# A change to a kernel

A Trainium2 kernel in Tile. Each change is traced through the code before it is run; then its result is given, and at the end why.

## The inputs

From the reference program:

~~~python
D_MODEL = 2048
BATCH = 1
SEQ = 512
DEPTH = 2
MEM_TOKENS = 256
EPS = 1e-6
ROPE_THETA = 10000.0
Q_BLOCK = 128
MLA_HEADS = D_MODEL // 256
QK_NOPE_DIM = 128
QK_ROPE_DIM = 64
QK_HEAD_DIM = QK_NOPE_DIM + QK_ROPE_DIM
V_HEAD_DIM = 128
Q_LORA_RANK = D_MODEL // 4
KV_LORA_RANK = D_MODEL // 8
MLA_WIDTH = MLA_HEADS * V_HEAD_DIM
CONV_WIDTH = D_MODEL // 4
CONV_K = 3
MEM_HEADS = 4
MEM_HEAD_DIM = D_MODEL // 16
MEM_WIDTH = MEM_HEADS * MEM_HEAD_DIM
MIX_WIDTH = MLA_WIDTH + CONV_WIDTH + MEM_WIDTH
IN_SPLITS = (Q_LORA_RANK, KV_LORA_RANK, QK_ROPE_DIM, CONV_WIDTH, CONV_WIDTH, CONV_WIDTH, MEM_WIDTH, MIX_WIDTH)
IN_COLS = Q_LORA_RANK + KV_LORA_RANK + QK_ROPE_DIM + 3 * CONV_WIDTH + MEM_WIDTH + MIX_WIDTH
kernel_name = "hybrid_mla_shortconv_memory_encoder"
_drawn_inputs = setup_inputs
def setup_inputs(seed: int = 0) -> dict:
    key = jax.random.key(seed)
    ks = jax.random.split(key, 16)
    f32 = jnp.float32
    def w(k, shape, fan_in):
        return jax.random.normal(k, shape, f32) * (fan_in ** -0.5)
    def gain(k, shape):
        return 1.0 + 0.02 * jax.random.normal(k, shape, f32)
    x = jax.random.normal(ks[0], (BATCH, SEQ, D_MODEL), f32)
    mem = jax.random.normal(ks[1], (BATCH, MEM_TOKENS, D_MODEL), f32)
    offset = jax.random.randint(ks[2], (BATCH, 1), 0, 4096, dtype=jnp.int32)
    positions = (offset + jnp.arange(SEQ, dtype=jnp.int32)[None, :]).astype(jnp.int32)
    return {
        "x": x,
        "mem": mem,
        "positions": positions,
        "pre_norm_g": gain(ks[3], (DEPTH, D_MODEL)),
        "w_in": w(ks[4], (DEPTH, D_MODEL, IN_COLS), D_MODEL),
        "q_norm_g": gain(ks[5], (DEPTH, Q_LORA_RANK)),
        "w_uq": w(ks[6], (DEPTH, Q_LORA_RANK, MLA_HEADS * QK_HEAD_DIM), Q_LORA_RANK),
        "kv_norm_g": gain(ks[7], (DEPTH, KV_LORA_RANK)),
        "w_ukv": w(ks[8], (DEPTH, KV_LORA_RANK, MLA_HEADS * (QK_NOPE_DIM + V_HEAD_DIM)), KV_LORA_RANK),
        "conv_w": w(ks[9], (DEPTH, CONV_K, CONV_WIDTH), CONV_K),
        "mem_norm_g": gain(ks[10], (DEPTH, D_MODEL)),
        "w_mk": w(ks[11], (DEPTH, D_MODEL, MEM_WIDTH), D_MODEL),
        "w_mv": w(ks[12], (DEPTH, D_MODEL, MEM_WIDTH), D_MODEL),
        "w_o": w(ks[13], (DEPTH, MIX_WIDTH, D_MODEL), MIX_WIDTH),
        "post_norm_g": gain(ks[14], (DEPTH, D_MODEL)),
    }
def setup_inputs(seed=0):
    import zlib
    import numpy as np
    out = dict(_drawn_inputs(seed))
    spreads = {}
    factors = {'q_norm_g': 8.0, 'kv_norm_g': 8.0, 'mem_norm_g': 8.0}
    for name, (base, spread) in spreads.items():
        noise = np.random.default_rng([zlib.crc32(name.encode()), seed]).standard_normal(out[name].shape)
        drawn = base * np.exp(spread * noise) if base else spread * noise
        out[name] = __import__('jax').numpy.asarray(drawn.astype(out[name].dtype))
    for name, factor in factors.items():
        out[name] = (out[name] * factor).astype(out[name].dtype)
    return out
~~~

## The kernel

This version passes the check below. Parts that the changes do not touch are left out, as marked.

~~~python
import concourse.bass as bass
import concourse.tile as tile
from concourse import mybir
from concourse.masks import make_identity
F32 = mybir.dt.float32
F32R = mybir.dt.float32r
I32 = mybir.dt.int32
AF = mybir.ActivationFunctionType
ALU = mybir.AluOpType
AX = mybir.AxisListType
P = 128
D = 2048
# ... lines 13 to 17 left out
NOPE = 128
# ... lines 19 to 26 left out
SC_MEM = 128 ** -0.5
# ... lines 28 to 34 left out
def inv_two_pi_parts(n, bits=12):
# ... lines 36 to 39 left out
    for _ in range(n):
# ... lines 41 to 52 left out
class Unit:
    def __init__(self, key, loads=(), more=None, plus=None, alloc=None, gain=None, keep=None, other=None):
        self.key = key
        self.loads = loads
        self.more = more
# ... lines 58 to 63 left out
class Program:
    def __init__(self, nc, raw, hi, lo, ahead=2, loads_ahead=6, more_ahead=5):
        self.nc = nc
        self.pools = raw, hi, lo
# ... lines 68 to 79 left out
    def add(self, fn, units=(), room=0.0, ahead=None):
        self.steps.append((list(units), fn, room, self.ahead if ahead is None else ahead))
    def defer(self, cost, fn):
        self.queue.append((cost, fn))
    def until(self, there):
        if not there():
            while not there():
                self.queue.pop(0)[1]()
            self.flush()
    def settle(self):
        while self.queue:
            self.queue.pop(0)[1]()
        self.flush()
    def run(self):
        nc = self.nc
        raw, hip, lop = self.pools
        seq = [u for us, *_ in self.steps for u in us]
# ... lines 97 to 101 left out
        after = {a: b for cs in users.values() for a, b in zip(cs, cs[1:])}
        first_more = [c for c, u in enumerate(seq) if u.more is not None and users[u.key][0] == c]
# ... lines 104 to 116 left out
                if u.loads:
                    t = raw.tile([P, 1024], F32, tag="raw", name=f"wr{len(tiles)}")
                    off = 0
                    for src in u.loads:
                        off = move(nc.sync, t, off, src)
                    tiles[u.key] = t[:, :off]
                if u.plus is not None:
                    t = raw.tile([P, 1024], F32, tag="raw", name=f"wr{len(tiles)}")
                    off = move(nc.sync, t, 0, u.plus)
                    tiles[at["load"]] = t[:, :off]
                    if u.keep is not None:
                        tiles[u.keep] = t[:, :off]
                at["load"] += 1
                if u.behind is not None:
                    u.behind()
        def more(c):
            u = seq[c]
            move(nc.gpsimd, tiles[u.key], 0, u.more, accum_op=ALU.add)
        self.load = load
        late = []
        def flush():
            while late:
# ... lines 139 to 145 stand in the diff
        def meet(key):
            if any(e[2:] == (key,) for e in late):
                flush()
        self.flush, self.later, self.meet = flush, later, meet
        def prep(upto):
            while at["prep"] < min(upto, len(seq)):
                c = at["prep"]
                load(c + 1)
                while first_more and first_more[0] <= c + self.more_ahead:
                    load(first_more[0] + 1)
                    more(first_more.pop(0))
                u = seq[c]
                src = tiles[u.key]
                if any(e[0] == u.key for e in late):
                    flush()
                if u.plus is not None:
                    nc.vector.tensor_tensor(src, src, tiles[c], op=ALU.add)
                if u.other is not None:
                    nc.vector.tensor_tensor(src, src, tiles[u.other], op=ALU.add)
                at["prep"] += 1
                n = src.shape[-1]
                if u.alloc is None:
                    hi = hip.tile([P, 1024], F32R, tag="wh", name=f"wh{c}")
                    lo = lop.tile([P, 1024], F32R, tag="wl", name=f"wl{c}")
                else:
                    hi, lo = u.alloc()
                outs[c] = (hi[:, :n], lo[:, :n])
                if u.gain is None:
                    nc.scalar.copy(hi[:, :n], src)
                    flush()
                    def rest(c=c, n=n, src=src, hi=hi, lo=lo):
                        nc.vector.tensor_tensor(lo[:, :n], src, hi[:, :n].bitcast(F32), op=ALU.subtract)
                        if c in after and seq[after[c]].more is not None:
                            more(after[c])
                    late.append((u.key, rest))
                    if not self.lag:
                        flush()
                else:
                    flush()
                    for k, g in enumerate(u.gain()):
                        h = slice(k * (n // 2), (k + 1) * (n // 2))
                        nc.scalar.activation(hi[:, h], src[:, h], AF.Copy, scale=g)
                        nc.vector.scalar_tensor_tensor(lo[:, h], src[:, h], g, hi[:, h].bitcast(F32),
                                                       op0=ALU.mult, op1=ALU.subtract)
# ... lines 190 to 192 left out
        for units, fn, room, ahead in self.steps:
            n = len(units)
            if n:
# ... lines 196 to 199 left out
                flush()
# ... lines 201 to 208 left out
        flush()
def encoder(tc, x, mem, positions, pre_norm_g, w_in, q_norm_g, w_uq, kv_norm_g, w_ukv, conv_w,
# ... lines 211 to 220 left out
    hi_p = pool("hi", bufs=3, reuse_waits="tile")
    lo_p = pool("lo", bufs=3, reuse_waits="tile")
    piece = pool("piece", bufs=PIECES, reuse_waits="tile")
    slabs = pool("slabs", bufs=SLABS, reuse_waits="tile")
    banks = pool("banks", bufs=8, space=bass.MemoryType.PSUM)
    dram = pool("dram", space=bass.MemoryType.DRAM)
    pr = Program(nc, raw_p, hi_p, lo_p)
    add = pr.add
    G = {}
    n_id = [0]
    def nm(s):
        n_id[0] += 1
        return f"{s}_{n_id[0]}"
    def bank(name="ps", dt=F32):
        return banks.tile([P, 512], dt, tag="bank", name=nm(name))
    def slab(name, dt=F32):
        return slabs.tile([P, D], dt, tag="slab", name=nm(name))
    def scrap(name, w=512, dt=F32):
        return piece.tile([P, 512], dt, tag="piece", name=nm(name))[:, :w]
    def small(w=1, tag="st"):
        return stat.tile([P, w], F32, tag=tag, name=nm(tag))
    def mm3(ps, a, b, first, last, **kw):
        (ah, al), (bh, bl) = a, b
        nc.tensor.matmul(ps, ah, bh, start=first, stop=False, **kw)
        nc.tensor.matmul(ps, ah, bl, start=False, stop=False, **kw)
        nc.tensor.matmul(ps, al, bh, start=False, stop=last, **kw)
# ... lines 247 to 255 stand in the diff
        r = small(w, "r")
        nc.gpsimd.tensor_tensor(r, ms, G["mhalf"][:, :w], op=ALU.pow)
        return r
    def row(t, src):
        nc.sync.dma_start(t, src.partition_broadcast(P))
    def setup():
        ident = scrap("ident", P)
        make_identity(nc, ident)
        identr = const.tile([P, P], F32R, name="identr")
        nc.vector.tensor_copy(identr, ident)
        mhalf = const.tile([P, 4], F32, name="mhalf")
        nc.gpsimd.memset(mhalf, -0.5)
        G.update(ident=identr.bitcast(F32), identr=identr, mhalf=mhalf, junk=const.tile([P, 512], mybir.dt.bfloat16, name="junk"))
        rows = scrap("rows", P)[:KT * 2 * depth + 18 * depth]
        n = KT * depth
        nc.scalar.dma_start(rows[:n], pre_norm_g.rearrange("l (k p) -> (l k) p", p=P))
        nc.scalar.dma_start(rows[n:2 * n], mem_norm_g.rearrange("l (k p) -> (l k) p", p=P))
        m = 2 * n + 12 * depth
        nc.scalar.dma_start(rows[2 * n:m], conv_w.rearrange("l k (c p) -> (l k c) p", p=P))
        nc.sync.dma_start(rows[m:m + 4 * depth], q_norm_g.rearrange("l (k p) -> (l k) p", p=P))
        nc.sync.dma_start(rows[m + 4 * depth:], kv_norm_g.rearrange("l (k p) -> (l k) p", p=P))
        G["rows"] = rows
# ... lines 278 to 282 left out
        ps = bank("cps")
# ... lines 284 to 298 left out
    def tables():
        n = NT * HALF
        v = {}
        def begin():
# ... lines 303 to 310 left out
            nc.vector.tensor_tensor(a2, ang, v["a1"].bitcast(F32), op=ALU.subtract)
            v["ti"] = scrap("rti", n, I32)
            nc.vector.memset(tot, 0.0)
        def term(hi, part):
            def g():
                a2, f, tot = (v["scr"][:, i, :] for i in (1, 3, 4))
                a = v["a1"].bitcast(F32) if hi else a2
                nc.vector.tensor_scalar_mul(v["ti"], a, part)
                nc.vector.scalar_tensor_tensor(f, a, part, v["ti"], op0=ALU.mult, op1=ALU.subtract)
                nc.vector.tensor_tensor(tot, tot, f, op=ALU.add)
            return g
        def wave(shift):
            def g():
# ... lines 324 to 331 left out
                nc.vector.tensor_scalar(f, f, MAGIC, None, op0=ALU.subtract)
                nc.vector.tensor_tensor(f, src, f, op=ALU.subtract)
# ... lines 334 to 345 left out
        for k in range(4, -1, -1):
            for hi in (False, True):
                pr.defer(0.8, term(hi, parts[k]))
# ... lines 349 to 351 left out
    class Left:
# ... lines 353 to 355 left out
        def split(self, name, p, src):
            t = self.ops[name, p] = slab(f"{name}{p}", F32R)
            c = src.shape[-1]
            hi, lo = (t[:, o:o + 1024].rearrange("p (k c) -> p k c", c=c) for o in (0, 1024))
            nc.scalar.copy(hi, src)
            pr.later(lambda: nc.vector.tensor_tensor(lo, src, hi.bitcast(F32), op=ALU.subtract), (name, p))
# ... lines 362 to 369 left out
    def combine(left, p, a11, a12, a21, a22):
        def put_off(fn, *args, **kw):
            def f():
                pr.flush()
# ... lines 374 to 377 left out
        put_off(nc.vector.tensor_tensor, a22, a22, a21, op=ALU.subtract)
        split("S1", a22)
        put_off(nc.vector.scalar_tensor_tensor, a22, a22, -1.0, a11, op0=ALU.mult, op1=ALU.subtract)
# ... lines 381 to 383 left out
        put_off(nc.vector.tensor_tensor, a21, a11, a21, op=ALU.subtract)
# ... lines 385 to 390 left out
    def group(left, key, w, block, slot, passes, final, hold=None, by_two=False):
        bk = {}
        apart = passes is HEAD or passes is FIRST
        def unit(q, c):
            def of(name, *loads, more=None, plus=None, alloc=None, **kw):
                return Unit((key, name, c), [block(h, j, c) for h, j in loads],
                            None if more is None else block(*more, c), None if plus is None else block(*plus, c), alloc,
# ... lines 398 to 404 left out
            if q == "P5":
                if passes is FIRST:
                    return of("T", (0, 0), more=(0, 1))
                return of("T", *([(0, 0)] if apart else []), plus=(0, 1))
            return {"P6": lambda: of("T", more=(1, 1)), "P4": lambda: of("T", more=(1, 0), alloc=hold),
# ... lines 410 to 412 left out
        def ended(q, tt):
            ps = bk[q][tt][:, :w]
            s = {(i, j): slot(i, j, tt) for i in range(2) for j in range(2)}
            if q == "P1":
                if apart:
                    nc.scalar.copy(s[1, 0], ps)
                elif passes is STEADY:
                    nc.scalar.copy(s[0, 0], ps)
# ... lines 421 to 423 left out
            elif q == "P2":
                if passes is SECOND or passes is FOUR:
                    nc.scalar.copy(s[0, 0], ps)
# ... lines 427 to 429 left out
            elif q == "P5":
                if apart:
                    plus(s[1, 1], s[1, 0], ps)
                else:
                    nc.scalar.copy(s[1, 1], ps)
            elif q == "P6":
                plus(s[1, 1], s[1, 1], ps)
                if passes is FOUR:
                    nc.vector.tensor_tensor(s[0, 1], bk["P3"][tt][:, :w], s[1, 1], op=ALU.subtract)
                    final(0, 1, tt)
            elif q == "P3" and passes is not FOUR:
                nc.vector.tensor_tensor(s[0, 1], ps, s[1, 1], op=ALU.subtract)
                final(0, 1, tt)
            elif q == "P7":
                nc.vector.scalar_tensor_tensor(s[1, 1], ps, -1.0, s[1, 1], op0=ALU.mult, op1=ALU.subtract)
# ... lines 445 to 447 left out
                else:
                    nc.scalar.copy(s[1, 0], ps)
# ... lines 450 to 459 left out
        def products(q, c, tt, ops):
            hi, lo = (a.rearrange("p (j c) -> p j c", j=2) for a in ops)
# ... lines 462 to 464 left out
            for j in range(2):
                mm3(bk[q][tt][:, :w], left.stationary(LEFT[q], 2 * c + j, tt), (hi[:, j, :], lo[:, j, :]),
                    c == 0 and j == 0 and not chained, c == 3 and j == 1, **({"skip_group_check": True} if chained else {}))
        def step(q, c):
            def f(*ops):
                if c == 0:
                    banks_for(q)
                for tt in range(2):
                    products(q, c, tt, ops[0])
                    if c == 3:
                        pr.flush()
# ... lines 476 to 485 left out
        def piece_of(q, tt, c):
            def f(*ops):
# ... lines 488 to 492 left out
                if c == 3:
                    pr.flush()
# ... lines 495 to 526 left out
    def transpose_rows(l, t, src, quarters=range(4), on=None):
# ... lines 528 to 531 left out
        for q in quarters:
# ... lines 533 to 535 left out
            if (on or (nc.vector if t < 2 else nc.scalar)) is nc.vector:
                nc.vector.tensor_tensor(hT[:, 4 * q:4 * q + 4, :], ps.rearrange("p (j c) -> p j c", j=4),
                                        g[:, 4 * q:4 * q + 4, :].broadcast_to([P, 4, P]), op=ALU.mult)
# ... lines 539 to 564 left out
    def projection(l):
# ... lines 566 to 570 left out
        C = {}
        def own(*names):
            def f():
                for n in names:
                    C[n] = slab(n).rearrange("p (t c) -> p t c", t=NT)
            return f
        def slot_of(a, b):
            return lambda i, j, tt: C[(a, b)[j]][:, 2 * i + tt, :]
        def fin_u(i, j, tt):
            t = 2 * i + tt
            key = "u", t
            C[key] = C.get(key, 0) + 1
            if C[key] == 2:
                nc.vector.tensor_tensor(C["gc"][:, t, :], C["gc"][:, t, :], C["xi"][:, t, :], op=ALU.mult)
        def fin_g(i, j, tt):
            t = 2 * i + tt
            key = "g", t
            C[key] = C.get(key, 0) + 1
            if j == 1:
                nc.scalar.activation(C["gg"][:, t, :], C["gg"][:, t, :], AF.Silu)
            if C[key] == 2:
                nc.vector.tensor_tensor(C["gb"][:, t, :], C["gb"][:, t, :], C["gg"][:, t, :], op=ALU.mult)
        def own_lat():
            two = [slab("lat") for _ in range(2)]
            C["lat"] = [two[t // 2][:, (t % 2) * 1024:(t % 2) * 1024 + 832] for t in range(NT)]
        lat = lambda i, j, tt: C["lat"][2 * i + tt][:, j * 416:(j + 1) * 416]
        skip = lambda i, j, tt: None
        L = G["left"]
        gs = [
            group(L, (l, 0), 512, block((O_GC, O_XI), 512), slot_of("gc", "xi"), HEAD if l else FIRST, fin_u,
                  by_two=l == 0),
            group(L, (l, 1), 512, block((O_GB, O_G + 1024), 512), slot_of("gb", "gg"), HEAD, fin_g),
            group(L, (l, 2), 512, block((O_G + 1536, O_QM), 512), slot_of("gm", "qm"), STEADY, skip),
            group(L, (l, 3), 416, block((0, 416), 416), lat, STEADY, skip),
            group(L, (l, 4), 512, block((O_G, O_G + 512), 512), slot_of("ga0", "ga1"), STEADY, skip),
        ]
        owns = [own("gc", "xi"), own("gb", "gg"), own("gm", "qm"), own_lat, own("ga0", "ga1")]
        return C, gs, owns
# ... lines 609 to 612 left out
    def mem_factor(t):
        def f():
            ssq = small(NT, "ssq4")
            for k in range(4):
                nc.scalar.activation(G["junk"], G[f"mraw{t}"][:, k * 512:(k + 1) * 512], AF.Square,
                                     accum_out=ssq[:, k:k + 1])
            tot = small(1, "tot2")
            nc.vector.tensor_reduce(tot, ssq, axis=AX.X, op=ALU.add)
            G[f"mr{t}"] = rsqrt_mean(tot, D)
        return f
    def mem_rows(t):
        def f():
            xt = G[f"mhs{t}"] = G.pop(f"mraw{t}")
            if t == 0:
                nc.scalar.activation(xt, xt, AF.Copy, scale=G[f"mr{t}"])
            else:
                for h in range(2):
                    cs = slice(h * 1024, (h + 1) * 1024)
                    nc.vector.tensor_scalar_mul(xt[:, cs], xt[:, cs], G[f"mr{t}"])
        return f
    def mem_turn(q):
        if q % 4 == 0:
            G.setdefault("mT", []).append((slab("mH", F32R), slab("mL", F32R)))
        ps = bank("mps")
        for j in range(2):
            for t in range(2):
                kt = 2 * q + j
# ... lines 640 to 648 stand in the diff
        t = slab(("mH", "mL")[i % 2], F32R)
        nc.gpsimd.dma_start(t, G["mTd"][i])
        if i % 2 == 0:
            G["mT half"] = t
        else:
            G.setdefault("mT", []).append((G.pop("mT half"), t))
    def mem_kt(kt, sl=slice(None)):
        return tuple(t.rearrange("p (k c) -> p k c", c=256)[:, kt % 8, sl] for t in G["mT"][kt // 8])
    def mem_steps(l):
        def unit(name, w, kp):
            return Unit((name, l, kp), [w[kp * 256:(kp + 1) * 256, :].rearrange("(a p) c -> p a c", p=P)],
                        gain=lambda: [G[f"gm_{l}"][:, 2 * kp + a:2 * kp + a + 1] for a in range(2)])
        def keys(kp):
            def f(wk):
                if kp == 0:
                    two = [bank("mk") for _ in range(2)]
                    G["mk"] = [two[i // 2][:, (i % 2) * MT:(i % 2 + 1) * MT] for i in range(4)]
                    G["mv"] = [bank("mv") for _ in range(2)]
                kh, kl = (a.rearrange("p (j c) -> p j c", j=2) for a in wk)
                for i in range(4):
                    for j in range(2):
                        mm3(G["mk"][i], (kh[:, j, i * P:(i + 1) * P], kl[:, j, i * P:(i + 1) * P]),
                            mem_kt(2 * kp + j), kp == 0 and j == 0 and i % 2 == 0, kp == 7 and j == 1,
                            skip_group_check=True)
                if kp == 7:
                    km = G["Km"] = slab("Km", F32R).rearrange("p (s i c) -> p s i c", s=2, i=4)
                    for i in range(4):
                        split_to(km[:, 0, i, :], km[:, 1, i, :], G["mk"][i])
            return f
        def values(kp):
            def f(wv):
                vh, vl = (a.rearrange("p (j c) -> p j c", j=2) for a in wv)
                for t in range(2):
                    for j in range(2):
                        mm3(G["mv"][t], mem_kt(2 * kp + j, slice(t * P, (t + 1) * P)), (vh[:, j, :], vl[:, j, :]),
                            kp == 0 and j == 0, kp == 7 and j == 1)
                if kp < 7:
                    return
                vm = G["Vm"] = slab("Vm", F32R).rearrange("p (s t c) -> p s t c", s=2, t=2)
                for t in range(2):
                    split_to(vm[:, 0, t, :], vm[:, 1, t, :], G["mv"][t])
                G.pop("mT")
                if l > 0:
                    for n in ("Km", "Vm"):
                        d = G[n + "d"] = dram.tile([P, D], F32, name=f"{n}d{l}")
                        nc.gpsimd.dma_start(d, G.pop(n).rearrange("p a b c -> p (a b c)").bitcast(F32))
            return f
        return [s for kp in range(8) for s in ((keys(kp), [unit("mk", w_mk[l], kp)], 0.8),
                                               (values(kp), [unit("mv", w_mv[l], kp)], 0.8))]
# ... lines 698 to 703 left out
        ps = bank("tps")
# ... lines 705 to 709 left out
            G["ys"][k] = slab("y").rearrange("p (j c) -> p j c", j=4)
        return G["ys"][k]
    def gate_turn(j, view, c):
        def f():
            ps = turn4(view, c)
            nc.scalar.activation(y_slab(j // 4)[:, j % 4, :], ps, AF.Silu)
        return f
    def conv_turn(l, c, C):
        def f():
            u = turn4(lambda t: C["gc"][:, t, :], c)
            y, w = y_slab(2)[:, c, :], G[f"cw{l}"]
            nc.vector.tensor_scalar_mul(y, u, w[:, 1, c:c + 1])
            nc.vector.scalar_tensor_tensor(y[:, 1:], u[:, :S - 1], w[:, 0, c:c + 1], y[:, 1:], op0=ALU.mult, op1=ALU.add)
            nc.vector.scalar_tensor_tensor(y[:, :S - 1], u[:, 1:], w[:, 2, c:c + 1], y[:, :S - 1],
                                           op0=ALU.mult, op1=ALU.add)
            g = turn4(lambda t: C["gb"][:, t, :], c)
            nc.vector.tensor_tensor(y, y, g, op=ALU.mult)
        return f
    def qm_turn(j, C):
        def f():
            if j == 0:
                G["Qm"] = tuple(slab(n, F32R).rearrange("p (i c) -> p i c", i=4) for n in ("QmH", "QmL"))
# ... lines 732 to 739 stand in the diff
        ssq = small(NT, "ssq4")
        for t, v in enumerate(views):
            nc.scalar.activation(junk, v, AF.Square, accum_out=ssq[:, t:t + 1])
        r = rsqrt_mean(ssq, n, NT)
        if by:
            nc.gpsimd.tensor_scalar(r, r, by, None, op0=ALU.mult)
        for t, v in enumerate(views):
            nc.vector.tensor_scalar_mul(v, v, r[:, t:t + 1])
    def latents_begin(l, C):
        G["q"] = [v[:, :QR_] for v in C["lat"]]
        G["kv"] = [v[:, O_KV:O_KV + KVR] for v in C["lat"]]
        normalise(G["q"], QR_, SC_MLA)
        normalise(G["kv"], KVR)
    def k_rope(C):
        v = {}
        def turned(t):
            if t == 0:
                v["m"] = scrap("kpm").rearrange("p (b t s i) -> p b t s i", b=2, t=NT, s=2)
            m1, m2 = v["m"][:, 0], v["m"][:, 1]
            kp = C["lat"][t][:, O_PE:O_PE + ROPE].rearrange("p (s i) -> p s i", s=2)
            nc.vector.tensor_tensor(m1[:, t], kp, G["cos2"][:, t], op=ALU.mult)
            for s in range(2):
                nc.vector.tensor_tensor(m2[:, t, s, :], kp[:, 1 - s, :], G["sin2"][:, t, s, :], op=ALU.mult)
        def ends():
            m1, m2 = v["m"][:, 0], v["m"][:, 1]
            nc.vector.tensor_tensor(m1, m1, m2, op=ALU.add)
            k_rope_split(m1)
        for t in range(NT):
            pr.defer(0.8, lambda t=t: turned(t))
        pr.defer(1.2, ends)
    def k_rope_split(m1):
# ... lines 771 to 773 left out
        for d in range(2):
            nc.scalar.copy(krA[:, :, d, :], kr)
        for d in range(2):
            nc.vector.tensor_tensor(krB[:, :, d, :], kr, krA[:, :, d, :].bitcast(F32), op=ALU.subtract)
        G["kr"] = krA, krB
    def k_rope_turn():
        pr.until(lambda: "kr" in G)
        kab = slab("KAB", F32R)
        for n, src in enumerate(G["kr"]):
            ps = bank("krps", F32R)
            for t in range(NT):
                nc.tensor.transpose(ps[:, t * P:(t + 1) * P], src[:, t].rearrange("p d i -> p (d i)"), G["identr"])
            nc.scalar.copy(kab[:, n * S:(n + 1) * S], ps.bitcast(F32))
        G.pop("kr")
        G["KA"], G["KB"] = kab[:, :S], kab[:, S:2 * S]
    def latent_turn(l, tag, j):
        def f():
            if j == 0:
                if tag == "cq":
                    G["cq"] = tuple(slab(n, F32R).rearrange("p (k c) -> p k c", c=S) for n in ("cqH", "cqL"))
                else:
                    both = slab("ckv", F32R).rearrange("p (s k c) -> p s k c", s=2, k=2)
                    G["ckv"] = both[:, 0], both[:, 1]
            views = G["q" if tag == "cq" else "kv"]
            ps = turn4(lambda t: views[t], j)
# ... lines 799 to 806 stand in the diff
        st = {}
        def keep():
            if "w" not in st:
                st["w"] = slab("qrH", F32R), slab("qrL", F32R)
                return tuple(t[:, :1024] for t in st["w"])
            return tuple(t[:, 1024:] for t in st["w"])
        units = [Unit(("qr", l, kp), [wl[:, 2 * kp + a, :, NOPE:] for a in range(2)], alloc=keep) for kp in range(2)]
        def products(t):
            def f(*ch):
                cH, cL = G["cq"]
                hi, lo = (a.rearrange("p (j c) -> p j c", j=4) for a in st["w"])
                ps = st["ps", t] = bank("qr")
                sl = slice(t * P, (t + 1) * P)
                for k in range(4):
                    mm3(ps, (cH[:, k, sl], cL[:, k, sl]), (hi[:, k, :], lo[:, k, :]), k == 0, k == 3)
            return f
        def rotate(t, sc):
            q8 = st.pop(("ps", t)).rearrange("p (h s i) -> p h s i", h=HEADS, s=2)
            m1 = sc[:, :512].rearrange("p (h s i) -> p h s i", h=HEADS, s=2)
            m2 = sc[:, 512:].rearrange("p (h s i) -> p h s i", h=HEADS, s=2)
            cos, sin = G["cos2"][:, t], G["sin2"][:, t]
            for s in range(2):
                nc.vector.tensor_tensor(m1[:, :, s, :], q8[:, :, s, :],
                                        cos[:, s:s + 1, :].broadcast_to([P, HEADS, HALF]), op=ALU.mult)
                nc.vector.tensor_tensor(m2[:, :, s, :], q8[:, :, 1 - s, :],
                                        sin[:, s:s + 1, :].broadcast_to([P, HEADS, HALF]), op=ALU.mult)
            nc.vector.tensor_tensor(m1, m1, m2, op=ALU.add)
            return m1.rearrange("p h s i -> p h (s i)")
        def rot(t):
            def g():
# ... lines 837 to 849 stand in the diff
                    for h in range(4):
                        nc.tensor.transpose(pt[:, h * P:(h + 1) * P], qs[:, 4 * g4 + h].rearrange("p s i -> p (s i)"),
                                            G["identr"])
                    nc.scalar.copy(G["QR"][g4][:, :, t * P:(t + 1) * P],
                                   pt.bitcast(F32).rearrange("p (h c) -> p h c", h=4))
            return g
        return [[(products(t), units if t == 0 else []), (rot(t), [])] for t in range(NT)], [(turn(t), []) for t in range(NT)]
    def qkv_steps(l, pair, st):
        wl = w_uq[l].rearrange("(a p) (h c) -> p a h c", p=P, c=NOPE + ROPE)
        qu = Unit(("uq", l, pair), [wl[:, :, 2 * pair + i, :NOPE] for i in range(2)])
        ku = Unit(("ukv", l, pair), [w_ukv[l].rearrange("(a p) c -> p a c", p=P)[:, :, pair * 512:(pair + 1) * 512]])
        def two(name):
            return slab(name, F32R).rearrange("p (s i c) -> p s i c", s=2, i=2)
        def fq(i):
            def g(*ch):
                if ch:
                    st["qw"] = ch[0]
                    st["Q"] = two("Q")
                hi, lo = (a[:, i * 512:(i + 1) * 512].rearrange("p (j c) -> p j c", j=4) for a in st["qw"])
                cH, cL = G["cq"]
                ps = bank("qps")
                for j in range(4):
                    mm3(ps, (hi[:, j, :], lo[:, j, :]), (cH[:, j, :], cL[:, j, :]), j == 0, j == 3)
                split_to(st["Q"][:, 0, i, :], st["Q"][:, 1, i, :], ps)
            return g
        def fk(i):
            def g(*ch):
# ... lines 877 to 879 left out
                hi, lo = st["kw"]
                cH, cL = G["ckv"]
                ps = bank("kps")
                for j in range(2):
                    mm3(ps, (hi[:, j, i * 256:i * 256 + P], lo[:, j, i * 256:i * 256 + P]),
                        (cH[:, j, :], cL[:, j, :]), j == 0, j == 1)
                split_to(st["K"][:, 0, i, :], st["K"][:, 1, i, :], ps)
            return g
        def fv(b):
            def g():
                if b == 0:
                    st["V"] = slab("V", F32R).rearrange("p (s k c) -> p s k c", s=2, k=NT)
                hi, lo = (a.rearrange("p j (h c) -> p j h c", h=2)[:, :, :, NOPE:] for a in st["kw"])
                cH, cL = G["ckv"]
                ps = bank("vps")
                for i in range(2):
                    sl = slice((2 * b + i) * P, (2 * b + i + 1) * P)
                    for j in range(2):
                        mm3(ps[:, i * 256:(i + 1) * 256].rearrange("p (h c) -> p h c", h=2),
                            (cH[:, j, sl], cL[:, j, sl]), (hi[:, j], lo[:, j]), j == 0, j == 1)
                p3 = ps.rearrange("p (i c) -> p i c", i=2)
                split_to(st["V"][:, 0, 2 * b:2 * b + 2, :], st["V"][:, 1, 2 * b:2 * b + 2, :], p3)
            return g
        return [(fq(0), [qu]), (fq(1), []), (fk(0), [ku]), (fk(1), []), (fv(0), []), (fv(1), [])]
    def head_iters(j, rope, src, keys):
        kts = keys // P
        st = {}
        def score(t):
            def g():
                QH, QL, KH, KL = src()[0]
                sl = slice(t * P, (t + 1) * P)
                ps = bank("sc")[:, :keys]
                mm3(ps, (QH[:, sl], QL[:, sl]), (KH, KL), True, rope is None)
                if rope is not None:
                    q = G["QR"][rope // 4][:, rope % 4, sl]
# ... lines 915 to 926 left out
        def trans(t):
            def g():
# ... lines 929 to 934 left out
                sl = slice((t % 2) * P, (t % 2 + 1) * P)
                split_to(st["PT"][:, 0, :kts, sl], st["PT"][:, 1, :kts, sl], ps.rearrange("p (k c) -> p k c", k=kts))
                st["PT", t // 2] = st["PT"]
            return g
        def av(b):
            def g():
# ... lines 941 to 947 left out
                if b == 1:
                    y = G["ys"][j // 4][:, j % 4, :]
                    nc.vector.tensor_tensor(y, st["o"], y, op=ALU.mult)
# ... lines 951 to 960 left out
        def src():
            Q, K, V = G["Qm"], G["Km"], G["Vm"]
            ds = slice(i * P, (i + 1) * P)
            return ((Q[0][:, i], Q[1][:, i], K[:, 0, i], K[:, 1, i]),
                    (lambda k: V[:, 0, k, ds], lambda k: V[:, 1, k, ds]))
        return head_iters(12 + i, None, src, MT)
    def pipeline(its, between):
        n = len(its)
        for k in range(max(n + 6, max(between) + 1)):
            if k < n:
                add(*its[k][0])
            for s in between.get(k, ()):
                add(*s)
            if 0 <= k - 3 < n:
                add(its[k - 3][1])
            if 0 <= k - 5 < n and its[k - 5][2]:
                add(its[k - 5][2])
    def spread(n, steps, start=0.0):
        out = {}
        for k, s in enumerate(steps):
            out.setdefault(int(n * start + k * n * (1 - start) / len(steps)), []).append(s)
        return out
# ... lines 983 to 1003 stand in the diff
                put([(g, []) for g in gates[2 * t:2 * t + 2]], rope[t])
            put(turns[:1])
        sts = [{} for _ in range(4)]
        qkv = qkv_steps(l, 0, sts[0])
        its = [it for i in range(4) for it in mem_head(i)]
        m = len(its)
        between = spread(m, qkv)
        for k, s in enumerate(turns[3:] if l == 0 else turns[1:]):
            between[k] = between.get(k, []) + [s]
        for pair in range(4):
            for i in range(2):
                its += mla_head(2 * pair + i, sts[pair])
            nxt = tail if pair == 3 else spread(6 if pair == 2 else 8, qkv_steps(l, pair + 1, sts[pair + 1]))
            if pair == 2:
# ... lines 1018 to 1025 stand in the diff
        a, b = ys[p], ys[2 + p]
        return a[:, :, :256], b[:, :, :256], a[:, :, 256:], b[:, :, 256:]
    def out_proj(l):
        last = l == depth - 1
        st = {"n": [0] * NT, "og": {}, "ssq": {}}
        def og(t):
            if t not in st["og"]:
                st["og"][t] = slab("og")
                st["ssq"][t] = small(4, f"ssqo{t}")
            return st["og"][t]
        def gains(g):
            def f():
                for j in range(2):
                    st["g", g, j] = scrap("g2")
                    nc.gpsimd.dma_start(st["g", g, j], post_norm_g[l, (2 * g + j) * 512:(2 * g + j + 1) * 512]
                                        .partition_broadcast(P))
            return f
        def block(g):
            def f(h, j, c):
                r = h * 1024 + c * 256
                k = (2 * g + j) * 512
                return w_o[l, r:r + 256, k:k + 512].rearrange("(a p) c -> p a c", p=P)
            return f
        def slot(g):
            return lambda i, j, tt: og(2 * i + tt)[:, (2 * g + j) * 512:(2 * g + j + 1) * 512]
        def fin(g):
            def f(i, j, tt):
                t, k = 2 * i + tt, 2 * g + j
                cs = slice(k * 512, (k + 1) * 512)
                def scale():
                    o = st["og"][t][:, cs]
                    nc.scalar.activation(G["junk"], o, AF.Square, accum_out=st["ssq"][t][:, k:k + 1])
                    if last and t == NT - 1 and k == 2:
                        st["o2"] = scrap("o2")
                        nc.vector.tensor_tensor(st["o2"], o, st["g", g, j], op=ALU.mult)
                    else:
                        nc.vector.tensor_tensor(o, o, st["g", g, j], op=ALU.mult)
# ... lines 1063 to 1082 left out
    def residual(l, st, t):
# ... lines 1084 to 1089 left out
        def part(c, n=1024):
# ... lines 1091 to 1093 left out
            nc.vector.scalar_tensor_tensor(xt[:, cs], o, st["r", t], xt[:, cs], op0=ALU.mult, op1=ALU.add)
# ... lines 1095 to 1121 left out
        ps = bank("warm")
        for k in range(n):
            nc.tensor.transpose(ps[:, (k % 4) * P:(k % 4 + 1) * P], G["ident"], G["ident"])
    def put(*passes):
        for steps in passes:
            for s in steps:
                add(*s)
    def weave(steps, extra, every):
        out, extra = [], list(extra)
        for k, s in enumerate(steps):
            out.append(s)
            if (k + 1) % every == 0 and extra:
                out.append(extra.pop(0))
        return out + extra
    written = ExitStack()
    def in_order(on):
        def f():
            pr.flush()
            pr.lag = on
            if on:
                written.enter_context(tc.manual_schedule(
                    engines={mybir.EngineType.DVE, mybir.EngineType.Activation}))
            else:
                written.close()
        return f
# ... lines 1147 to 1151 left out
        add(lambda t=t: first_load(t))
        add(lambda t=t: first_factor(t))
# ... lines 1154 to 1162 left out
    for l in range(depth):
        G["left"] = L = Left(True)
        C, gs, owns = projection(l)
        def use(L=L):
            G["left"] = L
# ... lines 1168 to 1184 left out
        else:
            ms = mem_steps(l)
            put(ms[:1])
# ... lines 1188 to 1190 left out
            put(ms[1:2])
            add(next_rows(0))
            put(ms[2:3])
            add(use)
            side = {0: next_factor(1), 1: next_rows(1), 3: next_factor(2), 5: next_rows(2), 7: next_factor(3),
                    9: next_rows(3)}
            ms = [(f, u, 0.3 if k < 11 else 1.0) for k, (f, u, _) in enumerate(ms)]
            for n in range(16):
# ... lines 1199 to 1204 left out
                put(ms[n + 3:n + 4])
                if n in side:
                    add(side[n])
        (a, b), (a1, b1) = gs[0][:2], gs[1][:2]
        add(owns[0])
        if l == 0:
            put(a[:1])
# ... lines 1212 to 1218 left out
            put(a[1:], b[:1])
            add(turn[2])
            add(lambda: right_half(0))
            put(b[1:3])
            add(turn[3])
            add(lambda: right_half(1))
            put(b[3:])
        else:
            put(a, b)
            add(in_order(False))
        add(owns[1])
        if l == 0:
            add(positions_load)
        put(a1, b1)
        if l == 0:
            add(tables)
        put(*gs[0][2:], *gs[1][2:])
        add(owns[2])
        put(gs[2][0])
        conv = [(conv_turn(l, c, C), []) for c in range(4)]
        put(weave(gs[2][1] + gs[2][2], conv, 2), *gs[2][3:])
        add(owns[3])
        put(*gs[3])
        add(owns[4])
        g4 = [s for steps in gs[4] for s in steps]
        put(g4[:4])
        add(lambda l=l, C=C: latents_begin(l, C))
        put(g4[4:8])
        if l > 0:
            add(lambda C=C: k_rope(C))
        put(g4[8:16])
        if l == 0:
            add(mem_load)
# ... lines 1252 to 1263 stand in the diff
        def low(p):
            return lambda: G["left"].split("A12", p, G["ys"][2 + p][:, :, :256])
        def use_y(Y=Y):
            G["left"] = Y
        def sums(p):
            def f():
                a, b = G["ys"][p], G["ys"][2 + p]
                left = G["left"]
                pr.defer(1.2, lambda: left.split("A11", p, a[:, :, :256]))
                pr.defer(1.2, lambda: left.split("A22", p, b[:, :, 256:]))
                combine(left, p, a[:, :, :256], b[:, :, :256], a[:, :, 256:], b[:, :, 256:])
            return f
        last_pair = {0: [(sums(0), []), g0[0][0]], 1: [g0[0][1]], 2: [g0[0][2]], 3: [g0[0][3]],
                     4: [g1[0][0]], 5: [g1[0][1]], 6: [g1[0][2]], 7: [g1[0][3]]}
        def route(l=l):
            if l == depth - 1:
                G["src"], G["dst"] = G["dst"], out[0]
            else:
                G["src"], G["dst"] = x[0], dram.tile([S, D], F32, name="xs")
        add(route)
        mixer(l, C, gates, {6: [(use_y, []), (low(0), [])], 7: [(low(1), [])]}, last_pair, [(f, []) for f in lat])
        add(sums(1))
        add(gains(0))
        put(*g0[1:])
# ... lines 1288 to 1291 left out
        add(in_order(True))
        put(g1[1], g1[2][:14])
# ... lines 1294 to 1296 left out
        put(g1[2][14:], g1[3])
        if l + 1 == depth:
            add(pr.settle)
            add(in_order(False))
# ... lines 1301 to 1321 left out
~~~

## The check

Each version is built for the chip and then run in the instruction-level simulator with its race detector on. The run must end, and the outputs must be finite and agree with the reference within bounds. A version can fail by a data race, a semaphore race, a deadlock, NaN or inf, wrong values, a read of memory that it has not written, or a refusal by the build. The simulator fills memory that was never written with NaN and refuses most reads of bytes that still belong to an earlier tile. Tile gives a tile its slot at its first write; tiles of one tag take their slots in the order in which the code first writes them, while other ready work may be reordered; a deadlock over slots is found when the kernel is built. The race detector takes semaphore waits and drains, with what follows from them, as order. Queue order serves between TensorE's matmuls and transposes, except in the row-tile case below; on another engine it does not order a compute instruction's write after an earlier compute instruction's read, whatever the distance. It also counts as data races, when nothing orders them, two engines on one PSUM bank and 32-partition quadrant, reads included; two matmuls from different row tiles of one tiling mode into one bank and quadrant; and two Pool instructions in which different Q7 cores both read or both write the same 16 partitions, the cores being counted from each operand's start partition. A wait on an engine's compute instruction covers its earlier compute instructions. Most reads of SBUF or PSUM bytes last written under another tensor's name are refused, padding included.

## Change 1, to the kernel above

~~~diff
--- before.py
+++ after.py
@@ -139,7 +139,6 @@
                 late.pop(0)[1]()
         def later(fn, key=None):
             if self.lag:
-                flush()
                 late.append((None, fn, key))
             else:
                 fn()
@@ -247,9 +246,6 @@
     def split_to(hi, lo, src):
         nc.scalar.copy(hi, src)
         nc.vector.tensor_tensor(lo, src, hi.bitcast(F32), op=ALU.subtract)
-    def split_later(hi, lo, src):
-        nc.scalar.copy(hi, src)
-        pr.later(lambda: nc.vector.tensor_tensor(lo, src, hi.bitcast(F32), op=ALU.subtract))
     def rsqrt_mean(ssq, n, w=1):
         ms = small(w, "ms")
         nc.gpsimd.tensor_scalar(ms, ssq, 1.0 / n, EPS, op0=ALU.mult, op1=ALU.add)
@@ -640,9 +636,8 @@
                 nc.tensor.transpose(ps[:, (2 * j + t) * P:(2 * j + t + 1) * P],
                                     G[f"mhs{t}"][:, kt * P:(kt + 1) * P], G["ident"])
         sl = slice((q % 4) * 512, (q % 4 + 1) * 512)
-        split_later(G["mT"][-1][0][:, sl], G["mT"][-1][1][:, sl], ps)
+        split_to(G["mT"][-1][0][:, sl], G["mT"][-1][1][:, sl], ps)
         if q % 4 == 3 and depth > 1:
-            pr.flush()
             for i in range(2):
                 nc.gpsimd.dma_start(G["mTd"][2 * (q // 4) + i], G["mT"][-1][i].bitcast(F32))
     def mem_reload(i):
@@ -732,8 +727,7 @@
             ps = turn4(lambda t: C["qm"][:, t, :], j)
             hi, lo = G["Qm"][0][:, j, :], G["Qm"][1][:, j, :]
             nc.scalar.activation(hi, ps, AF.Copy, scale=SC_MEM)
-            pr.later(lambda: nc.vector.scalar_tensor_tensor(lo, ps, SC_MEM, hi.bitcast(F32), op0=ALU.mult,
-                                                            op1=ALU.subtract))
+            nc.vector.scalar_tensor_tensor(lo, ps, SC_MEM, hi.bitcast(F32), op0=ALU.mult, op1=ALU.subtract)
         return f
     def normalise(views, n, by=None):
         junk = scrap("junk", n)
@@ -799,8 +793,7 @@
             H, L = G[tag]
             g = G[f"{tag}{l}"][:, j:j + 1]
             nc.scalar.activation(H[:, j, :], ps, AF.Copy, scale=g)
-            pr.later(lambda: nc.vector.scalar_tensor_tensor(L[:, j, :], ps, g, H[:, j, :].bitcast(F32), op0=ALU.mult,
-                                                            op1=ALU.subtract))
+            nc.vector.scalar_tensor_tensor(L[:, j, :], ps, g, H[:, j, :].bitcast(F32), op0=ALU.mult, op1=ALU.subtract)
         return f
     def q_rope_steps(l):
         wl = w_uq[l].rearrange("(a p) (h c) -> p a h c", p=P, c=NOPE + ROPE)
@@ -837,13 +830,12 @@
                 mr = rotate(t, raw_p.tile([P, 1024], F32, tag="raw", name=nm("rm")))
                 qs = st["qs", t] = raw_p.tile([P, 1024], F32R, tag="raw", name=nm("qs")).rearrange(
                     "p (h s i) -> p h s i", h=HEADS, s=2)
-                split_later(qs[:, :, 0, :], qs[:, :, 1, :], mr)
+                split_to(qs[:, :, 0, :], qs[:, :, 1, :], mr)
             return g
         def turn(t):
             def g():
                 if t == 0:
                     G["QR"] = [slab("QR", F32R).rearrange("p (h c) -> p h c", c=S) for _ in range(2)]
-                pr.flush()
                 qs = st.pop(("qs", t))
                 for g4 in range(2):
                     pt = bank("qrt", F32R)
@@ -983,21 +975,25 @@
     def mixer(l, C, gates, pair2, tail, lat):
         rope, turns = q_rope_steps(l)
         if l == 0:
-            ms = [(f, u, 1.0) for f, u, _ in mem_steps(l)]
-            add(lambda: k_rope(C))
-            for q in range(8):
-                add(lambda q=q: mem_turn(q))
-                put(lat[q:q + 1])
-                add(gates[q])
-                if q:
-                    put(ms[2 * q - 2:2 * q - 1])
-                if q == 5:
+            ms = [(f, u, 0.8) for f, u, _ in mem_steps(l)]
+            side = lat + [(g, []) for g in gates]
+            add(lambda: mem_turn(0))
+            put(side[:2])
+            add(lambda: mem_turn(1))
+            put(side[2:3])
+            side = side[3:]
+            for k in range(12):
+                put(ms[k:k + 1])
+                if k % 2:
+                    add(lambda k=k: mem_turn(k // 2 + 2))
+                put(side[:2 - k % 2])
+                side = side[2 - k % 2:]
+                if k == 1:
+                    add(lambda: k_rope(C))
+                if k == 9:
                     add(k_rope_turn)
-                if q > 5:
-                    put(rope[q - 6], turns[q - 7:q - 6])
-                if q:
-                    put(ms[2 * q - 1:2 * q])
-            put(rope[2], turns[1:2], ms[14:15], rope[3], turns[2:3], ms[15:])
+            put(side, rope[0], ms[12:13], rope[1], turns[:1], ms[13:14], rope[2], turns[1:2], ms[14:15], rope[3],
+                turns[2:3], ms[15:])
         else:
             add(mem_fetch)
             for t in range(NT):
@@ -1018,8 +1014,6 @@
                 nxt.update(pair2)
             for k, v in nxt.items():
                 between[m + 8 * pair + k] = v
-        if l == 0:
-            add(in_order(False))
         pipeline(its, between)
     def y_blocks(p):
         ys = G["ys"]
@@ -1252,12 +1246,12 @@
             G["mTd"] = dram.tile([4, P, D], F32, name="mTd")
         lat = [latent_turn(l, "cq", j) for j in range(4)] + [latent_turn(l, "ckv", j) for j in range(2)] + [k_rope_turn] * (l > 0)
         gm = lambda t, C=C: C["gm"][:, t, :]
-        more = [(f, []) for f in [gate_turn(12 + j, gm, j) for j in range(4)] + [qm_turn(j, C) for j in range(4)] +
-                (lat if l else [mem_factor(0), mem_factor(1), mem_rows(0), mem_rows(1)])]
+        lat = [gate_turn(12 + j, gm, j) for j in range(4)] + [qm_turn(j, C) for j in range(4)] + lat
         if l == 0:
-            add(in_order(True))
-        put(weave(g4[16:], more[:11], 1))
-        put(more[11:])
+            put(weave(g4[16:], [(f, []) for f in (mem_factor(0), mem_factor(1), mem_rows(0), mem_rows(1))], 2))
+        else:
+            put(weave(g4[16:], [(f, []) for f in lat[:11]], 1))
+            put([(f, []) for f in lat[11:]])
         gates = [gate_turn(j, lambda t, C=C, j=j: C["ga0" if j < 4 else "ga1"][:, t, :], j % 4) for j in range(8)]
         G["left"] = Y = Left(False)
         g0, g1, gains, fetch = out_proj(l)
~~~

### Trace

1. Diff in order.
 - `later`: the leading `flush()` goes, so `late` can hold several entries while `self.lag` is true.
 - `split_later` is deleted. `mem_turn` and `rot` use `split_to`, and two `pr.flush()` calls go (before the `mTd` DMA, and in `turn`).
 - `qm_turn` and `latent_turn` issue their DVE subtract at once, from PSUM tag "bank" into slabs.
 - `mixer`, l == 0: new order of `mem_turn`, `ms`, `side`, `k_rope`, `k_rope_turn` and `rope`; room goes from 1.0 to 0.8.
 - `in_order(False)` before `pipeline` goes, and so does `in_order(True)` before the g4 tail.
 - The g4 tail at l == 0 now carries only the four mem steps. Gate turns 12 to 15 and the qm turns move into the mixer through `lat`.

2. `in_order` state. Printed calls that remain: True before `put(g1[1], g1[2][:14])`, False after `put(a, b)` for l > 0, and False at `l + 1 == depth`. For depth 2 that is True (l=0), False (l=1), True (l=1), False (end). The removed True and False were one pair inside l == 0. `ExitStack.close()` permits re-entry. The nesting stays balanced.

3. Do the removed flushes leave a read of an unwritten lo half? In the l = 0 mixer no printed `in_order(True)` comes before, so lag is likely false and `later` would run its function directly. In the changed sites the subtract now follows the copy without a closure. `mem_turn(3)` and `mem_turn(7)` send `G["mT"][-1][i]` to DRAM after both `split_to` writes are traced, so the DMA depends on both. In `turn(t)`, `qs[:, :, 1, :]` was written in `rot(t)`. No late entry is needed at either place.

4. Does `later` without its flush lose order where lag stays true? Entries there come from `Left.split`, as `(None, fn, (name, p))`. `flush` pops from index 0, so order among entries is kept. `meet(key)` searches the whole list with `any(e[2:] == (key,) ...)`, so an older entry is still found. In-place changes of a source go through `put_off`, whose `f` begins with `pr.flush()`: `split("S1", a22)` is drained before the next `put_off` rewrites `a22`. `prep` also flushes after each hi copy. The body that calls `meet`, and lines 374-377, are left out. The printed lines show support for several entries and no overwrite ahead of a flush.

5. Mixer counts at l == 0. `lat` has 4 gate turns + 4 qm + 4 cq + 2 ckv = 14, since `[k_rope_turn] * (l > 0)` is empty. With 8 gates, `side` is 22. Before the loop 3 go. Twelve trips take 2 on even k and 1 on odd, 18 in all. `put(side, ...)` places the last one. None is lost or doubled.

6. Is each mT part written before its product? `mem_turn(q)` writes kt 2q and 2q+1; `ms[k]` reads kp = k//2, the same pair. First trips: turns 0 and 1 precede k = 0; k = 1 adds turn 2, needed at k = 4. Middle: k = 5 adds turn 4, which appends the second mH/mL pair; it is needed at k = 8. k = 9 adds turn 6, needed by `ms[12]`. Last: k = 11 adds turn 7, needed by `ms[14]`. `mem_kt` indexes `G["mT"][kt // 8]`: at k = 8 the second pair exists. `G.pop("mT")` runs in `ms[15]`, issued last.

7. RoPE order. `k_rope` at k = 1 appends to the queue behind the table terms; `k_rope_turn` at k = 9 calls `pr.until(lambda: "kr" in G)`, which drains FIFO until the split has run. The tables are therefore traced before `rope[0]`, which reads `cos2`. The 0.8 room changes only when pieces pop. `latents_begin` scales q and kv columns before; `k_rope` reads `O_PE` columns. cq begins at side index 8 (k = 3) and ckv at 12 and 13 (k = 6); both precede `qkv`.

8. Moved reads. Gate 12 to 15 read `C["gm"]` and qm reads `C["qm"]`, finished in group 2, with owner tiles still held in `C`. `Qm` slabs are made at j == 0, four indices into `side` (k = 0), ahead of `mem_head`. `mem_rows(t)` follows `mem_factor(t)` in the weave and precedes `mem_turn(0)`, which reads `mhs0` and `mhs1`. For l > 0 the new `lat` equals the old `more` (15 entries, split at 11), and the else branch places no `lat`.

9. Slab slots, a deadlock question. The total SLABS is left out, so a comparison is made. Old order at its worst (mem turn 4 to 5): mhs 2, y2, y3, Qm 2, cq 2, ckv, lat 2, mT 4, y0, y1, ga1 = 18. New order at `ms[7]`, k = 7: mhs 2, y2, y3, Qm 2, cq 2, ckv, lat 2 (if the k_rope pieces are still queued), mT 4, ga0, ga1 = 17. At k = 10, after `k_rope_turn`, lat is free and KAB is in: mhs 2, y2, y3, Qm 2, cq 2, ckv, KAB, mT 2, y0, y1, ga1 = 15. In the g4 tail fewer are live than before, because y3 and Qm are not yet made while group operands are. No growth appears.

10. PSUM and raw. `mk` holds 2 banks and `mv` 2, as before, leaving 4 for turns; `rot` keeps one "qr" bank and `turn` takes "qrt" banks in sequence. A turn bank is now released as soon as its subtract is done, sooner than with a late entry. Raw: `qs` of t = 0 lives until `turns[0]`, with one or two `ms` steps between, against two before. No cycle is visible, although the raw buffer count is left out.

11. Without `manual_schedule` the ACT and DVE instructions may be reordered, but each copy and subtract pair stays tied by tile dependencies (hi written, then read); semaphores are generated. All operands are unchanged: one PSUM tensor input per DVE instruction, f32r output in SBUF, within the Trainium skill's limit of one PSUM tensor input (PSUM — Partial Sum Buffer). GpSimd receives no PSUM operand.

12. Name check: no use of `split_later` remains in printed code; left-out lines cannot be judged.

13. Weighing: the riskiest access is a product reading a `Left.split` lo half that is still among several late entries; `if any(e[2:] == (key,) for e in late)` followed by `flush()` closes it. The next risk is slab slots, where the count does not rise. Forecast: the version is expected to pass.

Verdict before the run: it passes the check (chance of passing: 80 in 100).

### Result

The version passed the check. It also gave the right result on a Trainium2 chip.

## Why change 1 passed

A near version read memory that it had not written, or went out of bounds:

~~~text
RuntimeError: Attempt to read data for sbuf tensor mH_182_3577 (id: 511) accessed memory that's potentially conflicting with
  - S31_76_900 (line 236, 
~~~

From that version to this one:

~~~diff
--- before.py
+++ after.py
@@ -985,5 +985,5 @@
             for k in range(12):
                 put(ms[k:k + 1])
-                if k % 2 and k < 11:
+                if k % 2:
                     add(lambda k=k: mem_turn(k // 2 + 2))
                 put(side[:2 - k % 2])
~~~

The easiest place to break was the rebuilt l == 0 mixer loop, where each transposed memory block must be traced before the product that reads it. `mem_turn(q)` writes kt 2q and 2q+1, and `ms[k]` reads those of kp = k // 2. `if k % 2:` adds `mem_turn(k // 2 + 2)` at k = 1, 3, 5, 7, 9 and 11, giving turns 2 to 7. The last, turn 7, writes columns 1536 to 2047 of the second mH/mL pair. It precedes `ms[14:15]` and `ms[15:]`, which read kt 14 and 15 through `kt % 8` = 6 and 7.

The near version's `k % 2 and k < 11` drops exactly turn 7, so that quarter of the second pair is never written. Its slab slot still carries bytes of an earlier tile. The message names both: a read of `mH_182_3577` meets `S31_76_900`. The reader is likely the first matmul of `ms[14]`, since `mm3` takes the hi part first; the message does not name it. Without turn 7 the second pair's copies to `G["mTd"]` would be missing as well.

The deciding rule, that most reads of bytes still belonging to an earlier tile are refused, comes from the check and the message; which bytes are written comes from the code.

The trace in hindsight. Step 6 decided it: its last trip, "k = 11 adds turn 7, needed by `ms[14]`", is exactly what the near version loses. Step 13 ranked a `Left.split` lo half as riskiest, and did not name this place.

Step 10 is false in "with one or two `ms` steps between": only `ms[12]` lies between `rope[0]` and `turns[0]`. The old order had two, `ms[11]` and `ms[12]`. Step 4 is too wide in "`prep` also flushes after each hi copy": that holds where `u.gain is None`, while in the gain branch `flush()` stands before the `nc.scalar.activation` that writes hi.

The recounts of 22 side entries, 3 + 18 + 1, and of the old order's 18 slabs hold. Steps 2, 3, 4, 9, 10 and 12 leaned on left-out lines: other `in_order` calls and the initial lag, the body that calls `meet`, `SLABS`, the raw buffer count, and names in unprinted code. The pass settles those doubts for this version.

To carry over. When a loop that interleaves producers with consumers is re-indexed, list every producer index it emits up to the last trip, and match each to the first consumer of the bytes it writes.
